# A change to a kernel

A Trainium2 kernel in Tile. Each change is traced through the code before it is run; then its result is given, and at the end why.

## The inputs

From the reference program:

~~~python
D_MODEL = 2048
BATCH = 1
SEQ = 256
DEPTH = 2
N_MIXERS = 2
N_FOX = (DEPTH + 1) // 2
N_SWA = DEPTH // 2
Q_BLOCK = 128
FOX_HEADS = 16
FOX_HEAD_DIM = D_MODEL // FOX_HEADS
FOX_WIDTH = FOX_HEADS * FOX_HEAD_DIM
SWA_HEAD_DIM = 64
SWA_Q_HEADS = D_MODEL // SWA_HEAD_DIM
SWA_KV_HEADS = SWA_Q_HEADS // 8
SWA_GROUP = SWA_Q_HEADS // SWA_KV_HEADS
SWA_WINDOW = 128
ROPE_THETA = 500000.0
ROPE_DIM = SWA_HEAD_DIM // 4
D_FF = 5632
CONV_WIDTH = 3
DEEPNORM_ALPHA = (2.0 * DEPTH) ** 0.25
DEEPNORM_BETA = (8.0 * DEPTH) ** -0.25
LN_EPS = 1e-5
ADA_SCALE = 0.2
MAX_POS_OFFSET = 4096
kernel_name = "hybrid_fox_swa_sink_convffn_deepnorm_adaln"
_drawn_inputs = setup_inputs
def setup_inputs(seed: int = 0) -> dict:
    key = jax.random.key(seed)
    ks = jax.random.split(key, 20)
    f32 = jnp.float32
    n = lambda k, shape, s: (jax.random.normal(k, shape, f32) * s)
    D = D_MODEL
    x = n(ks[0], (BATCH, SEQ, D), 1.0)
    c = n(ks[1], (BATCH, D), 1.0)
    offset = jax.random.randint(ks[2], (BATCH, 1), 0, MAX_POS_OFFSET, dtype=jnp.int32)
    positions = (offset + jnp.arange(SEQ, dtype=jnp.int32)[None, :]).astype(jnp.int32)
    fox_w_in = n(ks[3], (N_FOX, D, 3 * FOX_WIDTH + FOX_HEADS), D ** -0.5)
    fox_b_f = n(ks[4], (N_FOX, FOX_HEADS), 0.1)
    fox_w_o = n(ks[5], (N_FOX, FOX_WIDTH, D), FOX_WIDTH ** -0.5 * DEEPNORM_BETA)
    swa_w_in = n(ks[6], (N_SWA, D, (SWA_Q_HEADS + 2 * SWA_KV_HEADS) * SWA_HEAD_DIM), D ** -0.5)
    swa_sinks = n(ks[7], (N_SWA, SWA_Q_HEADS), 0.5)
    swa_w_o = n(ks[8], (N_SWA, SWA_Q_HEADS * SWA_HEAD_DIM, D), (SWA_Q_HEADS * SWA_HEAD_DIM) ** -0.5 * DEEPNORM_BETA)
    ada_w = n(ks[9], (DEPTH, D, 6 * D), ADA_SCALE * D ** -0.5)
    ada_b = n(ks[10], (DEPTH, 6 * D), 0.02)
    ffn_w_up = n(ks[11], (DEPTH, D, 2 * D_FF), D ** -0.5)
    ffn_conv_w = n(ks[12], (DEPTH, CONV_WIDTH, 2 * D_FF), CONV_WIDTH ** -0.5)
    ffn_conv_b = n(ks[13], (DEPTH, 2 * D_FF), 0.02)
    ffn_w_down = n(ks[14], (DEPTH, D_FF, D), D_FF ** -0.5 * DEEPNORM_BETA)
    ln_mix_g = 1.0 + n(ks[15], (DEPTH, D), 0.02)
    ln_mix_b = n(ks[16], (DEPTH, D), 0.02)
    ln_ffn_g = 1.0 + n(ks[17], (DEPTH, D), 0.02)
    ln_ffn_b = n(ks[18], (DEPTH, D), 0.02)
    return {"x": x, "c": c, "positions": positions,
            "fox_w_in": fox_w_in, "fox_b_f": fox_b_f, "fox_w_o": fox_w_o,
            "swa_w_in": swa_w_in, "swa_sinks": swa_sinks, "swa_w_o": swa_w_o,
            "ada_w": ada_w, "ada_b": ada_b,
            "ffn_w_up": ffn_w_up, "ffn_conv_w": ffn_conv_w, "ffn_conv_b": ffn_conv_b, "ffn_w_down": ffn_w_down,
            "ln_mix_g": ln_mix_g, "ln_mix_b": ln_mix_b, "ln_ffn_g": ln_ffn_g, "ln_ffn_b": ln_ffn_b}
def setup_inputs(seed=0):
    import zlib
    import numpy as np
    out = dict(_drawn_inputs(seed))
    spreads = {}
    factors = {'fox_b_f': 6.275, 'swa_sinks': 8.0, 'ada_b': 2.834, 'ffn_conv_b': 6.378}
    for name, (base, spread) in spreads.items():
        noise = np.random.default_rng([zlib.crc32(name.encode()), seed]).standard_normal(out[name].shape)
        drawn = base * np.exp(spread * noise) if base else spread * noise
        out[name] = __import__('jax').numpy.asarray(drawn.astype(out[name].dtype))
    for name, factor in factors.items():
        out[name] = (out[name] * factor).astype(out[name].dtype)
    return out
~~~

## The kernel

This version passes the check below. Parts that the changes do not touch are left out, as marked.

~~~python
import math
from contextlib import ExitStack
import numpy as np
import concourse.bass as bass
import concourse.tile as tile
from concourse import mybir
from concourse._compat import with_exitstack
F32 = mybir.dt.float32
F32R = mybir.dt.float32r
I32 = mybir.dt.int32
AF = mybir.ActivationFunctionType
ALU = mybir.AluOpType
AX = mybir.AxisListType
P = 128
D = 2048
S = 256
NT = S // P
KC = D // P
DEPTH = 2
FH = 16
FW = 2048
SQ = 32
SKV = 4
SG = SQ // SKV
DH2 = 64
DFF = 5632
CW = 3
ALPHA = (2.0 * DEPTH) ** 0.25
EPS = 1e-5
ROPE_DIM = 16
ROPE_THETA = 500000.0
NEG = -1.0e30
WB = 512
UK = 4
@with_exitstack
def hybrid_trunk(ctx: ExitStack, tc: tile.TileContext, a: dict, out: bass.AP):
    nc = tc.nc
    f32 = lambda t: t.bitcast(F32)
    cst = ctx.enter_context(tc.tile_pool(name="cst", bufs=1))
    wp = ctx.enter_context(tc.tile_pool(name="wp", bufs=5))
    hl = ctx.enter_context(tc.tile_pool(name="hl", bufs=4))
    gp = ctx.enter_context(tc.tile_pool(name="gp", bufs=21))
    tp = ctx.enter_context(tc.tile_pool(name="tp", bufs=4))
    sp = ctx.enter_context(tc.tile_pool(name="sp", bufs=4))
    psp = ctx.enter_context(tc.tile_pool(name="psp", bufs=8, space=bass.MemoryType.PSUM))
    def wtile(name="w"):
        return wp.tile([P, UK, WB], F32, tag="w", name=name)
    def gtile(name="g"):
        return gp.tile([P, 2, S], F32R, tag="g", name=name)
    def ttile(name="t"):
        return tp.tile([P, 2 * S], F32, tag="t", name=name)
    def bank(name="sm"):
        return psp.tile([P, 512], F32, tag="ps", name=name)
    def w_banks():
        return [bank("ws").rearrange("p (a s) -> p a s", a=2) for _ in range(2)]
    def x_banks():
        return [bank("xs") for _ in range(NT)]
    def mm(o, lhsT, rhs, start=False, stop=False, **kw):
        nc.tensor.matmul(o, lhsT, rhs, start=start, stop=stop, **kw)
    def split(h, l, src):
        nc.scalar.copy(h, src)
        nc.vector.tensor_tensor(l, src, f32(h), op=ALU.subtract)
    def split_v(h, l, src):
        nc.vector.tensor_copy(h, src)
        nc.vector.tensor_tensor(l, src, f32(h), op=ALU.subtract)
    rows0 = ttile("rows0").rearrange("p (a b) -> p a b", b=P)
    NADA = 6 * KC
# ... lines 68 to 70 left out
    ident = cst.tile([P, P], F32, name="ident")
# ... lines 72 to 74 left out
    identr = cst.tile([P, P], F32R, name="identr")
    nc.vector.tensor_copy(identr, ident)
    ones = cst.tile([P, P], F32, name="ones")
# ... lines 78 to 84 left out
    mask = cst.tile([P, 2, P], F32R, name="mask")
    nc.vector.tensor_copy(mask, m0)
    sel = cst.tile([P, 2, FH], F32, name="sel")
# ... lines 88 to 92 left out
    x = cst.tile([P, NT, D], F32, name="x")
    csil = cst.tile([KC, P], F32, name="csil")
    nc.scalar.activation(csil, rows0[:KC, 0, :], AF.Silu)
    cact = cst.tile([P, KC], F32, name="cact")
# ... lines 97 to 99 left out
    acol = cst.tile([P, DEPTH, NADA], F32, name="acol")
# ... lines 101 to 103 left out
    NF = 2 * DFF // P
    HR = ROPE_DIM // 2
    lcol = cst.tile([P, 4, DEPTH, KC], F32, name="lcol")
    ccol = cst.tile([P, DEPTH, CW + 1, NF], F32, name="ccol")
    sink = cst.tile([P, SQ], F32, name="sink")
    nsink = cst.tile([P, SQ], F32, name="nsink")
    sint = cst.tile([P, NT, HR], F32, name="sint")
    cost = cst.tile([P, NT, HR], F32, name="cost")
# ... lines 112 to 115 left out
        for q, nm in enumerate(("ln_mix_g", "ln_mix_b", "ln_ffn_g", "ln_ffn_b")):
# ... lines 117 to 138 left out
    def rotary():
        nc.sync.dma_start(sink, a["swa_sinks"][0].partition_broadcast(P))
        posr = cst.tile([NT, P], I32, name="posr")
        nc.sync.dma_start(posr, a["positions"].rearrange("b (t p) -> (b t) p", p=P))
        yield
        nc.vector.tensor_scalar_mul(nsink, sink, -1.0)
        posf = cst.tile([NT, P], F32, name="posf")
        nc.vector.tensor_copy(posf, posr)
        yield
        pt = bank()
        nc.tensor.transpose(pt[:, :NT], posf, ident[:NT, :NT])
        yield
        posc = cst.tile([P, NT], F32, name="posc")
        nc.vector.tensor_copy(posc, pt[:, :NT])
        inv = [float(np.float32(ROPE_THETA ** (-2.0 * i / ROPE_DIM))) for i in range(HR)]
        ang = cst.tile([P, NT, HR], F32, name="ang")
        for i in range(HR):
            nc.vector.tensor_scalar_mul(ang[:, :, i], posc, inv[i])
        nturn = cst.tile([P, NT, HR], F32, name="nturn")
        nint = cst.tile([P, NT, HR], I32, name="nint")
        nc.vector.tensor_scalar_mul(nturn, ang, 1.0 / (2.0 * math.pi))
        nc.vector.tensor_copy(nint, nturn)
        nc.vector.tensor_copy(nturn, nint)
        c1 = 6.28125
        c2 = float(np.float32(np.floor((2 * math.pi - c1) * 2 ** 21) / 2 ** 21))
        c3 = 2 * math.pi - c1 - c2
        for cc in (c1, c2, c3):
            nc.vector.scalar_tensor_tensor(ang, nturn, -cc, ang, op0=ALU.mult, op1=ALU.add)
        PI = float(np.nextafter(np.float32(math.pi), np.float32(0)))
        nc.vector.tensor_scalar(ang, ang, PI, -PI, op0=ALU.min, op1=ALU.max)
        nc.vector.scalar_tensor_tensor(nturn, ang, -1.0, ang, op0=ALU.mult, op1=ALU.max)
        nc.vector.tensor_scalar(nturn, nturn, -1.0, 0.5 * math.pi, op0=ALU.mult, op1=ALU.add)
        yield
        nc.scalar.activation(sint, ang, AF.Sin)
        nc.scalar.activation(cost, nturn, AF.Sin)
    feeds, post = [], []
    def defer(gen):
        post.append(gen)
    def run_post():
        for g in list(post):
            if next(g, post) is post:
                post.remove(g)
    def flush():
        while post:
            run_post()
    def halve(w2):
        h = hl.tile([P, 2, WB], F32R, tag="wh", name="wh")
        l = hl.tile([P, 2, WB], F32R, tag="wl", name="wl")
        split(h, l, w2)
        return h, l
    def stream(wsrc, row0, col, ks, use):
        for u in range(0, len(ks), UK):
            kk = ks[u:u + UK]
            r0 = (row0 + kk[0]) * P
            w = wtile()
            nc.sync.dma_start(w[:, :len(kk), :],
                              wsrc[r0:r0 + len(kk) * P, col:col + WB].rearrange("(k p) f -> p k f", p=P))
            for j in range(0, len(kk), 2):
                if feeds:
                    feeds.pop(0)()
                h, l = halve(w[:, j:j + 2, :])
                run_post()
                use(kk[j], h, l)
                tick()
    def x_mm(ps, kc, h, l, stat, last):
        for i in range(2):
            for t in range(NT):
                xh, xl = stat(kc + i, t)
                mm(ps[t], xh, h[:, i, :], start=kc + i == 0)
                mm(ps[t], xh, l[:, i, :])
                mm(ps[t], xl, h[:, i, :], stop=kc + i == last)
    def w_mm(ps, kc, h, l, last=KC - 1):
        for i in range(2):
            for f in range(4):
# ... lines 213 to 216 left out
                mm(o, wl, hH[:, kc + i, :], stop=kc + i == last, skip_group_check=True)
    def x_stationary(wsrc, col, k0, nk, stat):
        ps = x_banks()
        stream(wsrc, k0, col, list(range(nk)), lambda kc, h, l: x_mm(ps, kc, h, l, stat, nk - 1))
        return ps
    def w_stationary(wsrc, col):
        ps = w_banks()
        stream(wsrc, 0, col, list(range(KC)), lambda kc, h, l: w_mm(ps, kc, h, l))
        return ps
    bg = {"wait": [], "run": [], "n": 0, "at": 0, "gap": 1, "lag": 1}
    def later(gens):
        bg["wait"].extend(gens)
    def step():
        bg["n"] += 1
        for e in list(bg["run"]):
            e[1] += 1
            if e[1] % bg["lag"] == 0 and next(e[0], bg) is bg:
                bg["run"].remove(e)
        if bg["wait"] and bg["n"] >= bg["at"]:
            g = bg["wait"].pop(0)
            bg["at"] = bg["n"] + bg["gap"]
            if next(g, bg) is not bg:
                bg["run"].append([g, 0])
    def drain():
        while bg["wait"] or bg["run"]:
            step()
    def tick():
        ada_tick()
        if not feeds:
            step()
    cols = {}
    gates = {}
    ada_list = [(0, 2), (0, 3), (0, 4), (0, 5), (1, 0), (1, 1), (1, 3), (1, 2), (1, 4), (1, 5)]
    ada = {"gen": None, "debt": 0.0, "rate": 0.0, "gate_free": True}
    def ada_vector(l, v):
        acc = cst.tile([P, D], F32, tag="acc", name="acc")
        if v % 3 == 2:
            nc.gpsimd.memset(acc, 0.0)
            nc.sync.dma_start(acc[0:1, :], a["ada_b"][l:l + 1, v * D:(v + 1) * D])
        for k in range(KC):
            w = wp.tile([P, D], F32, tag="w", name="wa")
            nc.sync.dma_start(w, a["ada_w"][l, k * P:(k + 1) * P, v * D:(v + 1) * D])
            if k == 0 and v % 3 != 2:
                nc.vector.tensor_scalar_mul(acc, w, cact[:, 0:1])
            else:
                nc.vector.scalar_tensor_tensor(acc, w, cact[:, k:k + 1], acc, op0=ALU.mult, op1=ALU.add)
            yield
        if v % 3 == 2:
            while not ada["gate_free"]:
                yield
            ada["gate_free"] = False
            g = cst.tile([P, D], F32, tag="gate", name="gate")
            for j in range(D // 512):
# ... lines 270 to 274 left out
        else:
# ... lines 276 to 279 left out
            cv = cst.tile([P, KC], F32, tag=f"cv{v}", name="cv")
# ... lines 281 to 290 left out
    def ada_tick():
        ada["debt"] += ada["rate"]
        while ada["debt"] >= 1.0:
            ada["debt"] -= 1.0
            ada_step()
    def ada_need(l, v):
        while (l, v) not in cols and (l, v) not in gates:
            ada_step()
    hH = cst.tile([P, KC, S], F32R, name="hH")
    hL = cst.tile([P, KC, S], F32R, name="hL")
    def mod_turn(k):
        ps = bank()
# ... lines 303 to 313 left out
    def hstat(kc, t):
        return hH[:, kc, t * P:(t + 1) * P], hL[:, kc, t * P:(t + 1) * P]
    def modulate(G, B, norm):
        def feed(k):
            if k % 4 == 0:
                norm(k // 4)
            mod_pair(G, B, k, mod_turn(k))
        feeds.extend([lambda k=k: feed(k) for k in range(0, KC, 2)])
        for _ in range(2):
            feeds.pop(0)()
    def opening(halves, proj):
        CB = 2 * P
        for v in range(2):
            cols[0, v] = cst.tile([P, KC], F32, tag=f"cv{v}", name="cv")
        def sums(cb, v, acc, ps):
            for hf in range(2):
                w = wp.tile([P, KC // 2, CB], F32, tag="w", name="wo")
                r0 = hf * (D // 2)
                nc.sync.dma_start(w, a["ada_w"][0, r0:r0 + D // 2, v * D + cb * CB:v * D + (cb + 1) * CB]
                                  .rearrange("(k p) f -> p k f", p=P))
                for k in range(KC // 2):
                    kc = hf * (KC // 2) + k
                    if k >= KC // 2 - 1:
                        for j in range(2):
                            c = 2 * v + j
                            mm(ps[:, c:c + 1], w[:, k, j * P:(j + 1) * P], cact[:, kc:kc + 1],
                               start=c == 0 and kc == KC // 2 - 1, skip_group_check=True)
                    elif kc < 2:
                        nc.vector.tensor_scalar_mul(acc[:, v, k % 2, :], w[:, k, :], cact[:, kc:kc + 1])
                    else:
                        nc.vector.scalar_tensor_tensor(acc[:, v, k % 2, :], w[:, k, :], cact[:, kc:kc + 1],
                                                       acc[:, v, k % 2, :], op0=ALU.mult, op1=ALU.add)
        accs = cst.tile([P, D], F32, tag="acc", name="oacc").rearrange("p (c v q f) -> p c v q f", c=2, v=2, q=2)
        for cb in range(D // CB + 1):
# ... lines 348 to 369 left out
    stats = cst.tile([P, NT, D // 512, nc.vector.BN_STATS_DIM], F32, name="stats")
    mhalf = cst.tile([P, 1], F32, name="mhalf")
    nc.gpsimd.memset(mhalf, -0.5)
    def residual(ps, d, gate, last):
        for t in range(NT):
            tmp = ttile()
            nc.vector.tensor_tensor(tmp, ps[t], gate[:, d * 512:(d + 1) * 512], op=ALU.mult)
            xs = x[:, t, d * 512:(d + 1) * 512]
            nc.vector.tensor_tensor(xs, xs, tmp, op=ALU.add)
            if last:
                nc.vector.bn_stats(stats[:, t, d, :], xs)
            yield
    def moments():
        mvs = []
        for t in range(NT):
            mv = sp.tile([P, 2], F32, tag="mv", name="mv")
            nc.vector.bn_aggr(mv, stats[:, t].rearrange("p a b -> p (a b)"))
            rs = sp.tile([P, 1], F32, tag="rs", name="rs")
            nc.gpsimd.tensor_scalar_add(rs, mv[:, 1:2], EPS)
            nc.gpsimd.tensor_tensor(rs, rs, mhalf, op=ALU.pow)
            mvs.append((mv, rs))
        return mvs
    def normaliser():
        mvs = moments()
        def chunk(d):
            for t in range(NT):
                xs = x[:, t, d * 512:(d + 1) * 512]
                nc.vector.tensor_scalar(xs, xs, mvs[t][0][:, 0:1], mvs[t][1], op0=ALU.subtract, op1=ALU.mult)
        return chunk
    def ln_rows(name, l):
        gb = wp.tile([P, D], F32, tag="w", name="lng")
        bb = wp.tile([P, D], F32, tag="w", name="lnb")
        nc.sync.dma_start(gb, a[name + "_g"][l].partition_broadcast(P))
        nc.sync.dma_start(bb, a[name + "_b"][l].partition_broadcast(P))
        return gb, bb
    def affine(name, l):
        gb, bb = ln_rows(name, l)
        yield
        for d in range(D // 512):
            c = slice(d * 512, (d + 1) * 512)
            for t in range(NT):
                nc.vector.scalar_tensor_tensor(x[:, t, c], x[:, t, c], ALPHA, gb[:, c], op0=ALU.mult, op1=ALU.mult)
                nc.vector.scalar_tensor_tensor(x[:, t, c], bb[:, c], ALPHA, x[:, t, c], op0=ALU.mult, op1=ALU.add)
                yield
    def scaled():
        for d in range(D // 512):
            nc.scalar.mul(x[:, :, d * 512:(d + 1) * 512], x[:, :, d * 512:(d + 1) * 512], ALPHA)
            yield
    def merged(l, v, lng, lnb, ll):
        sh, sc = cols[l, v], cols[l, v + 1]
        G = sp.tile([P, KC], F32, tag="G", name="G")
        B = sp.tile([P, KC], F32, tag="B", name="B")
        nc.vector.tensor_tensor(G, sc, lcol[:, lng, ll, :], op=ALU.mult)
        nc.vector.tensor_tensor(B, sc, lcol[:, lnb, ll, :], op=ALU.mult)
        nc.vector.tensor_tensor(B, B, sh, op=ALU.add)
        return G, B
    def probs(S_ps, skc=None, nskc=None):
        regs = ((0, P), (P, 3 * P))
        nm = sp.tile([P, 2], F32, tag="nm", name="nm")
        for r, (b, e) in enumerate(regs):
            nc.vector.tensor_reduce(nm[:, r:r + 1], S_ps[:, b:e], axis=AX.X, op=ALU.max, negate=True)
        if skc is not None:
            nc.vector.tensor_scalar_min(nm, nm, nskc)
        pr = tp.tile([P, 3 * P], F32, tag="pr", bufs=2, name="pr")
        ss = sp.tile([P, 2], F32, tag="ss", name="ss")
        for r, (b, e) in enumerate(regs):
            nc.scalar.activation(pr[:, b:e], S_ps[:, b:e], AF.Exp, bias=nm[:, r:r + 1],
                                 accum_out=ss[:, r:r + 1])
        if skc is not None:
            es = sp.tile([P, 2], F32, tag="es", name="es")
            nc.scalar.activation(es, nm, AF.Exp, bias=skc)
            nc.vector.tensor_tensor(ss, ss, es, op=ALU.add)
        nc.vector.reciprocal(ss, ss)
        for r, (b, e) in enumerate(regs):
            nc.vector.tensor_scalar_mul(pr[:, b:e], pr[:, b:e], ss[:, r:r + 1])
        return pr
    def attend(scores, o_halves, v, sinks=()):
        sps = bank("S")
        scores(sps)
        yield
        pr = probs(sps, *sinks)
        yield
        tps = bank("T")
        for b in range(3):
            nc.tensor.transpose(tps[:, b * P:(b + 1) * P], pr[:, b * P:(b + 1) * P], ident)
        yield
        pT = f32(gtile("pT")).rearrange("p a b -> p (a b)")[:, :3 * P]
        nc.scalar.copy(pT, tps[:, :3 * P])
        yield
        ops = bank("o")
        for b, (d0, s0, s1) in enumerate(((0, 0, 2 * P), (P, 2 * P, 3 * P))):
            mm(ops[:, d0:S], v(b), pT[:, s0:s1], start=b == 0, stop=b == 1, skip_group_check=True)
        yield
        rr, oh, ol = o_halves()
        split(oh, ol, ops[rr, :S])
    def o_tile(kc):
        if kc >= KC - 4:
            return hH[:, kc, :], hL[:, kc, :]
        g = gtile("oT")
        return g[:, 0, :], g[:, 1, :]
    def out_proj(oT, full, w_o, l):
        def stat(kc, t):
            while kc not in full:
                step()
            return oT[kc][0][:, t * P:(t + 1) * P], oT[kc][1][:, t * P:(t + 1) * P]
        ps = {d: x_banks() for d in range(2)}
        def part(d, ks):
            stream(w_o, 0, d * WB, ks, lambda kc, h, l_: x_mm(ps[d], kc, h, l_, stat, KC - 1))
        for ks in (range(0, 8), range(8, 12)):
            for d in range(2):
                part(d, list(ks))
        ada_need(l, 2)
        for d in range(D // WB):
            if d < 2:
                part(d, list(range(12, KC)))
            else:
                ps[d] = x_banks()
                part(d, list(range(KC)))
            defer(residual(ps[d], d, gates[l, 2], True))
        flush()
        ada["gate_free"] = True
    def fox(l, j):
        w_in, w_o = a["fox_w_in"][j], a["fox_w_o"][j]
        scale = float(P) ** -0.5
        A0 = cst.tile([P, S], F32, name="A0")
        Bm = cst.tile([P, S], F32R, name="Bm")
        bfc = cst.tile([P, 1], F32, name="bfc")
        nc.gpsimd.memset(bfc, 0.0)
        for b in range(4):
            nc.sync.dma_start(bfc[32 * b:32 * b + FH, :], a["fox_b_f"][j:j + 1].rearrange("l h -> h l"))
        wf = wp.tile([P, KC, FH], F32, tag="w", name="wf")
# ... lines 501 to 538 left out
        ready = []
        oT, full = {}, set()
        def evac_v(ps, V, then=None):
            for t in range(NT):
                v = f32(gtile("v")).rearrange("p a b -> p (a b)")
                nc.scalar.copy(v, ps[t])
                V.append(v)
                yield
            if then is not None:
                later(then)
        def evac_qk(ps, part, qk):
            for b in range(2):
                th, tl = gtile("qh"), gtile("ql")
                if part == 0:
                    o = ttile().rearrange("p (j s) -> p j s", j=2)
                    nc.scalar.mul(o, ps[b], scale)
                    split_v(th, tl, o)
                else:
                    split(th, tl, ps[b])
                qk.append((th, tl))
                yield
        def head(blk, hh, q, k, V):
            h = blk * 4 + hh
            assert ready
            qh, ql = (i[:, hh % 2, :] for i in q[hh // 2])
            kh, kl = (i[:, hh % 2, :] for i in k[hh // 2])
            A = tp.tile([P, S], F32R, tag="A", bufs=2, name="A")
            nc.vector.tensor_scalar(A, A0, sel[:, 0, h:h + 1], sel[:, 1, h:h + 1],
                                    op0=ALU.mult, op1=ALU.add)
            yield
            def scores(sps):
                for r in range(2):
                    o = sps[:, r * P:(r + 1) * P + r * P]
                    qs = slice(r * P, (r + 1) * P)
                    ks = slice(0, (r + 1) * P)
                    mm(o, A[:, qs], Bm[:, ks], start=True, skip_group_check=True)
                    mm(o, qh[:, qs], kh[:, ks], skip_group_check=True)
                    mm(o, qh[:, qs], kl[:, ks], skip_group_check=True)
                    mm(o, ql[:, qs], kh[:, ks], skip_group_check=True)
                    mm(sps[:, 2 * r * P:(2 * r + 1) * P], identr, mask[:, 1, :], stop=True,
                       skip_group_check=True)
            def o_halves():
                oT[h] = o_tile(h)
                full.add(h)
                return slice(0, P), oT[h][0], oT[h][1]
            hs = slice(hh * P, (hh + 1) * P)
            yield from attend(scores, o_halves, lambda b: V[b][:, hs])
        pq, pk, pv = w_banks(), w_banks(), x_banks()
        def first_halves(k):
            rows = slice(k * P, (k + 2) * P)
            wa, wb = wtile(), wtile()
            ws = (wa[:, 0:2, :], wa[:, 2:4, :], wb[:, 0:2, :])
            for w2, col in zip(ws, (0, FW, 2 * FW)):
                nc.sync.dma_start(w2, w_in[rows, col:col + WB].rearrange("(k p) f -> p k f", p=P))
            return [halve(w2) for w2 in ws]
        def first_block(k, hs):
            w_mm(pq, k, *hs[0])
            w_mm(pk, k, *hs[1])
            x_mm(pv, k, *hs[2], hstat, KC - 1)
        opening(first_halves, first_block)
        later([forget(), columns(), rotary(), scaled()])
        ada["rate"] = 0.55
        for blk in range(4):
            q, k, V = [], [], []
            if blk > 0:
                pq = w_stationary(w_in, blk * WB)
            defer(evac_qk(pq, 0, q))
            if blk > 0:
                pk = w_stationary(w_in, FW + blk * WB)
            defer(evac_qk(pk, 1, k))
            if blk > 0:
                pv = x_stationary(w_in, 2 * FW + blk * WB, 0, KC, hstat)
            defer(evac_v(pv, V, [head(blk, hh, q, k, V) for hh in range(4)]))
        out_proj(oT, full, w_o, l)
    def rope(t, buf, nh):
        t1, t2, t3 = (tp.tile([P, SG, HR], F32, tag=n, bufs=1, name=n)[:, :nh, :] for n in ("r1", "r2", "r3"))
        a1, a2 = buf[:, :, 0:HR], buf[:, :, HR:2 * HR]
        cs = cost[:, t:t + 1, :].broadcast_to([P, nh, HR])
        sn = sint[:, t:t + 1, :].broadcast_to([P, nh, HR])
        nc.vector.tensor_tensor(t1, a1, sn, op=ALU.mult)
        nc.vector.tensor_tensor(t2, a2, sn, op=ALU.mult)
        nc.vector.tensor_tensor(t3, a1, cs, op=ALU.mult)
        nc.vector.tensor_tensor(a2, a2, cs, op=ALU.mult)
        nc.vector.tensor_tensor(a1, t3, t2, op=ALU.subtract)
        nc.vector.tensor_tensor(a2, a2, t1, op=ALU.add)
    def swa(l, j):
        w_in, w_o = a["swa_w_in"][j], a["swa_w_o"][j]
        KOFF = SQ * DH2
        kT = [[gtile("kT") for _ in range(SKV // 2)] for _ in range(2)]
        V = [f32(gtile("V")).rearrange("p a (h u d) -> p (a h) u d", h=2, u=2) for _ in range(NT)]
        oT, full = {}, set()
        def evac_kv(t, ps):
            kv = ttile("kv")
            nc.scalar.copy(kv, ps)
            kk = kv[:, 0:SKV * DH2].rearrange("p (h d) -> p h d", d=DH2)
            vv = kv[:, SKV * DH2:].rearrange("p (h d) -> p h d", d=DH2)
            rope(t, kk, SKV)
            kd = ttile("kd")
            kdv = kd.rearrange("p (h u d) -> p h u d", u=2, d=DH2)
            for dup in range(2):
                nc.scalar.copy(kdv[:, :, dup, :], kk)
            yield
            for dup in range(2):
                nc.scalar.copy(V[t][:, :, dup, :], vv)
            kp = bank("kp")
            for h in range(SKV):
                nc.tensor.transpose(kp[:, h * P:(h + 1) * P], kd[:, h * P:(h + 1) * P], ident)
            kpv = kp.rearrange("p (h s) -> p h s", s=P)
            yield
            for b in range(SKV // 2):
                split(kT[0][b][:, :, t * P:(t + 1) * P], kT[1][b][:, :, t * P:(t + 1) * P],
                      kpv[:, 2 * b:2 * b + 2, :])
        def evac_q(g, ps):
            qs_, qT = [], []
            for t in range(NT):
                qb = ttile("qb")
                nc.scalar.mul(qb, ps[t], DH2 ** -0.5)
                rope(t, qb.rearrange("p (h d) -> p h d", d=DH2), SG)
                qs_.append(qb)
            yield
            qps = []
            for pp in range(2):
                qp = bank("qp")
                for jj in range(2):
                    for t in range(NT):
                        pr = 2 * pp + jj
                        nc.tensor.transpose(qp[:, (2 * jj + t) * P:(2 * jj + t + 1) * P],
                                            qs_[t][:, pr * P:(pr + 1) * P], ident)
                qps.append(qp)
            yield
            for pp in range(2):
                th, tl = gtile("qh"), gtile("ql")
                split(th, tl, qps[pp].rearrange("p (j s) -> p j s", j=2))
                qT.append((th, tl))
            later([head(g, e, qT) for e in range(SG)])
        def head(g, e, qT):
            h = g * SG + e
            pr = e // 2
            qh, ql = (q[:, pr % 2, :] for q in qT[pr // 2])
            rr = slice((e % 2) * DH2, (e % 2 + 1) * DH2)
            kh, kl = (kT[i][g // 2][rr, g % 2, :] for i in range(2))
            def scores(sps):
                for r in range(2):
                    o = sps[:, r * P:(r + 1) * P + r * P]
                    qs = slice(r * P, (r + 1) * P)
                    ks = slice(0, (r + 1) * P)
                    mk = mask[:, 1, :] if r == 0 else mask.rearrange("p a b -> p (a b)")
                    mm(o, identr, mk, start=True, skip_group_check=True)
                    mm(o, qh[rr, qs], kh[:, ks], skip_group_check=True)
                    mm(o, qh[rr, qs], kl[:, ks], skip_group_check=True)
                    mm(o, ql[rr, qs], kh[:, ks], stop=True, skip_group_check=True)
            def o_halves():
                kc = h // 2
                if e % 2 == 0:
                    oT[kc] = o_tile(kc)
                else:
                    full.add(kc)
                return rr, oT[kc][0][rr, :], oT[kc][1][rr, :]
            vd = lambda v: v[:, g].rearrange("p u d -> p (u d)")
            yield from attend(scores, o_halves, lambda b: vd(V[b]),
                              (sink[:, h:h + 1], nsink[:, h:h + 1]))
        ps = x_stationary(w_in, KOFF, 0, KC, hstat)
        for t in range(NT):
            defer(evac_kv(t, ps[t]))
        for g in range(SKV):
            ps = x_stationary(w_in, g * WB, 0, KC, hstat)
            defer(evac_q(g, ps))
        out_proj(oT, full, w_o, l)
    def conv_ffn(l):
        w_up, w_dn = a["ffn_w_up"][l], a["ffn_w_down"][l]
        NB = DFF // WB
        cw = lambda j, f: ccol[:, l, j, f:f + 1]
        def conv(pf, f):
            u = tp.tile([P, S], F32, tag="u", bufs=3, name="u")
            nc.scalar.activation(u, pf, AF.Identity, bias=cw(CW, f), scale=cw(2, f))
            nc.vector.scalar_tensor_tensor(u[:, 1:], pf[:, :S - 1], cw(1, f), u[:, 1:],
                                           op0=ALU.mult, op1=ALU.add)
            nc.vector.scalar_tensor_tensor(u[:, 2:], pf[:, :S - 2], cw(0, f), u[:, 2:],
                                           op0=ALU.mult, op1=ALU.add)
            return u
        def evac(ps, f0, then):
            u = None
            for f in range(5):
                v = conv(ps[f // 2][:, f % 2, :], f0 + f) if f < 4 else None
                if u is not None:
                    then(f - 1, u)
                u = v
                yield
        def silu(sil):
            def f_(f, u):
                nc.scalar.activation(sil[f // 2][:, (f % 2) * S:(f % 2 + 1) * S], u, AF.Silu)
            return f_
        def gated(sil, gT):
            def f_(f, u):
                nc.vector.tensor_tensor(u, u, sil[f // 2][:, (f % 2) * S:(f % 2 + 1) * S], op=ALU.mult)
                g = gtile("gT")
                split(g[:, 0, :], g[:, 1, :], u)
                gT.append(g)
            return f_
        sbs = [(0, 4), (4, 8), (8, NB)]
        for si, (b0, b1) in enumerate(sbs):
            gT = []
            for b in range(b0, b1):
                ps = w_stationary(w_up, b * WB)
                sil = [ttile("sil") for _ in range(2)]
                defer(evac(ps, b * 4, silu(sil)))
                ps = w_stationary(w_up, DFF + b * WB)
                defer(evac(ps, DFF // P + b * 4, gated(sil, gT)))
            def stat(kc, t):
                while kc >= len(gT):
                    run_post()
                return gT[kc][:, 0, t * P:(t + 1) * P], gT[kc][:, 1, t * P:(t + 1) * P]
            if si == 0:
                drain()
            ada_need(l, 5)
            for d in range(D // WB):
                ps = x_stationary(w_dn, d * WB, b0 * 4, (b1 - b0) * 4, stat)
                defer(residual(ps, d, gates[l, 5], si == len(sbs) - 1))
        flush()
        ada["gate_free"] = True
    for l in range(DEPTH):
        if l > 0:
            ada_need(l, 0)
            ada_need(l, 1)
            modulate(*merged(l, 0, 2, 3, l - 1), normaliser())
            later([affine("ln_ffn", l - 1)])
            ada["rate"] = 0.5
            swa(l, l // 2)
        else:
            fox(l, l // 2)
        ada_need(l, 3)
        ada_need(l, 4)
        modulate(*merged(l, 3, 0, 1, l), normaliser())
        later([affine("ln_mix", l)])
        ada["rate"] = (0.27, 0.3)[l]
        conv_ffn(l)
    gb, bb = ln_rows("ln_ffn", DEPTH - 1)
    mvs = moments()
    ov = out[0].rearrange("(t p) d -> p t d", p=P)
    for d in range(D // 512):
        c = slice(d * 512, (d + 1) * 512)
        for t in range(NT):
            mv, rs = mvs[t]
            nc.vector.scalar_tensor_tensor(x[:, t, c], x[:, t, c], mv[:, 0:1], gb[:, c],
                                           op0=ALU.subtract, op1=ALU.mult)
            nc.vector.scalar_tensor_tensor(x[:, t, c], x[:, t, c], rs, bb[:, c], op0=ALU.mult, op1=ALU.add)
        nc.sync.dma_start(ov[:, :, c], x[:, :, c])
_INS = ["x", "c", "positions", "fox_w_in", "fox_b_f", "fox_w_o", "swa_w_in", "swa_sinks", "swa_w_o",
        "ada_w", "ada_b", "ffn_w_up", "ffn_conv_w", "ffn_conv_b", "ffn_w_down",
        "ln_mix_g", "ln_mix_b", "ln_ffn_g", "ln_ffn_b"]
def kernel(**inputs):
# ... lines 790 to 796 left out
    for name in _INS:
        v = _np.ascontiguousarray(inputs[name])
        arrays[f"in_{name}_dram"] = v
        args[name] = nc.dram_tensor(f"in_{name}_dram", v.shape, _mybir.dt.from_np(v.dtype),
                                    kind="ExternalInput").ap()
    out = nc.dram_tensor("out_0_dram", (1, S, D), F32, kind="ExternalOutput").ap()
# ... lines 803 to 807 left out
~~~

## The check

Each version is built for the chip and then run in the instruction-level simulator with its race detector on. The run must end, and the outputs must be finite and agree with the reference within bounds. A version can fail by a data race, a semaphore race, a deadlock, NaN or inf, wrong values, a read of memory that it has not written, or a refusal by the build. The simulator fills memory that was never written with NaN and refuses most reads of bytes that still belong to an earlier tile. Tile gives a tile its slot at its first write; tiles of one tag take their slots in the order in which the code first writes them, while other ready work may be reordered; a deadlock over slots is found when the kernel is built. The race detector takes semaphore waits and drains, with what follows from them, as order. Queue order serves between TensorE's matmuls and transposes, except in the row-tile case below; on another engine it does not order a compute instruction's write after an earlier compute instruction's read, whatever the distance. It also counts as data races, when nothing orders them, two engines on one PSUM bank and 32-partition quadrant, reads included; two matmuls from different row tiles of one tiling mode into one bank and quadrant; and two Pool instructions in which different Q7 cores both read or both write the same 16 partitions, the cores being counted from each operand's start partition. A wait on an engine's compute instruction covers its earlier compute instructions. Most reads of SBUF or PSUM bytes last written under another tensor's name are refused, padding included.

## Change 1, to the kernel above

~~~diff
--- before.py
+++ after.py
@@ -35,16 +35,18 @@
 @with_exitstack
 def hybrid_trunk(ctx: ExitStack, tc: tile.TileContext, a: dict, out: bass.AP):
     nc = tc.nc
+    if []:
+        ctx.enter_context(tc.manual_schedule(engines={getattr(mybir.EngineType, e) for e in []}))
     f32 = lambda t: t.bitcast(F32)
     cst = ctx.enter_context(tc.tile_pool(name="cst", bufs=1))
-    wp = ctx.enter_context(tc.tile_pool(name="wp", bufs=5))
+    wp = ctx.enter_context(tc.tile_pool(name="wp", bufs=10))
     hl = ctx.enter_context(tc.tile_pool(name="hl", bufs=4))
-    gp = ctx.enter_context(tc.tile_pool(name="gp", bufs=21))
+    gp = ctx.enter_context(tc.tile_pool(name="gp", bufs=24))
     tp = ctx.enter_context(tc.tile_pool(name="tp", bufs=4))
     sp = ctx.enter_context(tc.tile_pool(name="sp", bufs=4))
     psp = ctx.enter_context(tc.tile_pool(name="psp", bufs=8, space=bass.MemoryType.PSUM))
     def wtile(name="w"):
-        return wp.tile([P, UK, WB], F32, tag="w", name=name)
+        return wp.tile([P, 2, WB], F32, tag="w", name=name)
     def gtile(name="g"):
         return gp.tile([P, 2, S], F32R, tag="g", name=name)
     def ttile(name="t"):
@@ -57,6 +59,9 @@
         return [bank("xs") for _ in range(NT)]
     def mm(o, lhsT, rhs, start=False, stop=False, **kw):
         nc.tensor.matmul(o, lhsT, rhs, start=start, stop=stop, **kw)
+    def pin(ins, on=True):
+        if on:
+            tc.keep_in_program_order(ins)
     def split(h, l, src):
         nc.scalar.copy(h, src)
         nc.vector.tensor_tensor(l, src, f32(h), op=ALU.subtract)
@@ -171,7 +176,15 @@
         yield
         nc.scalar.activation(sint, ang, AF.Sin)
         nc.scalar.activation(cost, nturn, AF.Sin)
-    feeds, post = [], []
+    feeds, post, work = [], [], []
+    def then(fn):
+        work.append(fn)
+        if len(work) == 1 and not ahead[0]:
+            settle()
+    ahead = [0]
+    def settle(left=0):
+        while work and (ahead[0] > left or not left):
+            work.pop(0)()
     def defer(gen):
         post.append(gen)
     def run_post():
@@ -184,22 +197,25 @@
     def halve(w2):
         h = hl.tile([P, 2, WB], F32R, tag="wh", name="wh")
         l = hl.tile([P, 2, WB], F32R, tag="wl", name="wl")
-        split(h, l, w2)
+        pin(nc.scalar.copy(h, w2), False)
+        pin(nc.vector.tensor_tensor(l, w2, f32(h), op=ALU.subtract), False)
         return h, l
     def stream(wsrc, row0, col, ks, use):
-        for u in range(0, len(ks), UK):
-            kk = ks[u:u + UK]
-            r0 = (row0 + kk[0]) * P
+        for kc in ks[::2]:
+            r0 = (row0 + kc) * P
             w = wtile()
-            nc.sync.dma_start(w[:, :len(kk), :],
-                              wsrc[r0:r0 + len(kk) * P, col:col + WB].rearrange("(k p) f -> p k f", p=P))
-            for j in range(0, len(kk), 2):
-                if feeds:
-                    feeds.pop(0)()
-                h, l = halve(w[:, j:j + 2, :])
+            pin(nc.sync.dma_start(w, wsrc[r0:r0 + 2 * P, col:col + WB].rearrange("(k p) f -> p k f", p=P)), True)
+            if feeds:
+                feeds.pop(0)()
+            h, l = halve(w)
+            def go(kc=kc, h=h, l=l):
+                ahead[0] -= 1
                 run_post()
-                use(kk[j], h, l)
+                use(kc, h, l)
                 tick()
+            ahead[0] += 1
+            work.append(go)
+            settle(2)
     def x_mm(ps, kc, h, l, stat, last):
         for i in range(2):
             for t in range(NT):
@@ -254,13 +270,15 @@
             nc.gpsimd.memset(acc, 0.0)
             nc.sync.dma_start(acc[0:1, :], a["ada_b"][l:l + 1, v * D:(v + 1) * D])
         for k in range(KC):
-            w = wp.tile([P, D], F32, tag="w", name="wa")
-            nc.sync.dma_start(w, a["ada_w"][l, k * P:(k + 1) * P, v * D:(v + 1) * D])
-            if k == 0 and v % 3 != 2:
-                nc.vector.tensor_scalar_mul(acc, w, cact[:, 0:1])
-            else:
-                nc.vector.scalar_tensor_tensor(acc, w, cact[:, k:k + 1], acc, op0=ALU.mult, op1=ALU.add)
-            yield
+            for c in range(0, D, D // 2):
+                w = wtile("wa").rearrange("p a f -> p (a f)")
+                pin(nc.sync.dma_start(w, a["ada_w"][l, k * P:(k + 1) * P, v * D + c:v * D + c + D // 2]), True)
+                ac = acc[:, c:c + D // 2]
+                if k == 0 and v % 3 != 2:
+                    pin(nc.vector.tensor_scalar_mul(ac, w, cact[:, 0:1]), True)
+                else:
+                    pin(nc.vector.scalar_tensor_tensor(ac, w, cact[:, k:k + 1], ac, op0=ALU.mult, op1=ALU.add), True)
+                yield
         if v % 3 == 2:
             while not ada["gate_free"]:
                 yield
@@ -326,18 +344,18 @@
         for v in range(2):
             cols[0, v] = cst.tile([P, KC], F32, tag=f"cv{v}", name="cv")
         def sums(cb, v, acc, ps):
-            for hf in range(2):
-                w = wp.tile([P, KC // 2, CB], F32, tag="w", name="wo")
-                r0 = hf * (D // 2)
-                nc.sync.dma_start(w, a["ada_w"][0, r0:r0 + D // 2, v * D + cb * CB:v * D + (cb + 1) * CB]
+            QK = 1024 // CB
+            for kq in range(0, KC, QK):
+                w = wp.tile([P, QK, CB], F32, tag="w", name="wo")
+                nc.sync.dma_start(w, a["ada_w"][0, kq * P:(kq + QK) * P, v * D + cb * CB:v * D + (cb + 1) * CB]
                                   .rearrange("(k p) f -> p k f", p=P))
-                for k in range(KC // 2):
-                    kc = hf * (KC // 2) + k
-                    if k >= KC // 2 - 1:
+                for k in range(QK):
+                    kc = kq + k
+                    if kc % 8 >= 8 - 1:
                         for j in range(2):
                             c = 2 * v + j
                             mm(ps[:, c:c + 1], w[:, k, j * P:(j + 1) * P], cact[:, kc:kc + 1],
-                               start=c == 0 and kc == KC // 2 - 1, skip_group_check=True)
+                               start=c == 0 and kc == 8 - 1, skip_group_check=True)
                     elif kc < 2:
                         nc.vector.tensor_scalar_mul(acc[:, v, k % 2, :], w[:, k, :], cact[:, kc:kc + 1])
                     else:
@@ -397,10 +415,12 @@
                 nc.vector.tensor_scalar(xs, xs, mvs[t][0][:, 0:1], mvs[t][1], op0=ALU.subtract, op1=ALU.mult)
         return chunk
     def ln_rows(name, l):
-        gb = wp.tile([P, D], F32, tag="w", name="lng")
-        bb = wp.tile([P, D], F32, tag="w", name="lnb")
-        nc.sync.dma_start(gb, a[name + "_g"][l].partition_broadcast(P))
-        nc.sync.dma_start(bb, a[name + "_b"][l].partition_broadcast(P))
+        gb, bb = [], []
+        for c in range(0, D, D // 2):
+            for b, nm in ((gb, "_g"), (bb, "_b")):
+                w = wtile("ln")
+                nc.sync.dma_start(w.rearrange("p a f -> p (a f)"), a[name + nm][l, c:c + D // 2].partition_broadcast(P))
+                b += [w[:, 0, :], w[:, 1, :]]
         return gb, bb
     def affine(name, l):
         gb, bb = ln_rows(name, l)
@@ -408,8 +428,8 @@
         for d in range(D // 512):
             c = slice(d * 512, (d + 1) * 512)
             for t in range(NT):
-                nc.vector.scalar_tensor_tensor(x[:, t, c], x[:, t, c], ALPHA, gb[:, c], op0=ALU.mult, op1=ALU.mult)
-                nc.vector.scalar_tensor_tensor(x[:, t, c], bb[:, c], ALPHA, x[:, t, c], op0=ALU.mult, op1=ALU.add)
+                nc.vector.scalar_tensor_tensor(x[:, t, c], x[:, t, c], ALPHA, gb[d], op0=ALU.mult, op1=ALU.mult)
+                nc.vector.scalar_tensor_tensor(x[:, t, c], bb[d], ALPHA, x[:, t, c], op0=ALU.mult, op1=ALU.add)
                 yield
     def scaled():
         for d in range(D // 512):
@@ -430,7 +450,7 @@
             nc.vector.tensor_reduce(nm[:, r:r + 1], S_ps[:, b:e], axis=AX.X, op=ALU.max, negate=True)
         if skc is not None:
             nc.vector.tensor_scalar_min(nm, nm, nskc)
-        pr = tp.tile([P, 3 * P], F32, tag="pr", bufs=2, name="pr")
+        pr = f32(gtile("pr")).rearrange("p a b -> p (a b)")[:, :3 * P]
         ss = sp.tile([P, 2], F32, tag="ss", name="ss")
         for r, (b, e) in enumerate(regs):
             nc.scalar.activation(pr[:, b:e], S_ps[:, b:e], AF.Exp, bias=nm[:, r:r + 1],
@@ -441,9 +461,9 @@
             nc.vector.tensor_tensor(ss, ss, es, op=ALU.add)
         nc.vector.reciprocal(ss, ss)
         for r, (b, e) in enumerate(regs):
-            nc.vector.tensor_scalar_mul(pr[:, b:e], pr[:, b:e], ss[:, r:r + 1])
+            nc.scalar.mul(pr[:, b:e], pr[:, b:e], ss[:, r:r + 1])
         return pr
-    def attend(scores, o_halves, v, sinks=()):
+    def attend(scores, o_halves, rr, v, sinks=()):
         sps = bank("S")
         scores(sps)
         yield
@@ -458,9 +478,9 @@
         yield
         ops = bank("o")
         for b, (d0, s0, s1) in enumerate(((0, 0, 2 * P), (P, 2 * P, 3 * P))):
-            mm(ops[:, d0:S], v(b), pT[:, s0:s1], start=b == 0, stop=b == 1, skip_group_check=True)
-        yield
-        rr, oh, ol = o_halves()
+            mm(ops[rr, d0:S], v(b), pT[:, s0:s1], start=b == 0, stop=b == 1, skip_group_check=True)
+        yield
+        oh, ol = o_halves()
         split(oh, ol, ops[rr, :S])
     def o_tile(kc):
         if kc >= KC - 4:
@@ -473,26 +493,27 @@
                 step()
             return oT[kc][0][:, t * P:(t + 1) * P], oT[kc][1][:, t * P:(t + 1) * P]
         ps = {d: x_banks() for d in range(2)}
+        then(lambda: ada.update(rate=(1.2, 1.0)[l]))
         def part(d, ks):
             stream(w_o, 0, d * WB, ks, lambda kc, h, l_: x_mm(ps[d], kc, h, l_, stat, KC - 1))
         for ks in (range(0, 8), range(8, 12)):
             for d in range(2):
                 part(d, list(ks))
-        ada_need(l, 2)
+        then(lambda: ada_need(l, 2))
         for d in range(D // WB):
             if d < 2:
                 part(d, list(range(12, KC)))
             else:
                 ps[d] = x_banks()
                 part(d, list(range(KC)))
-            defer(residual(ps[d], d, gates[l, 2], True))
+            then(lambda d=d: defer(residual(ps[d], d, gates[l, 2], True)))
+        settle()
         flush()
         ada["gate_free"] = True
     def fox(l, j):
         w_in, w_o = a["fox_w_in"][j], a["fox_w_o"][j]
         scale = float(P) ** -0.5
-        A0 = cst.tile([P, S], F32, name="A0")
-        Bm = cst.tile([P, S], F32R, name="Bm")
+        A0, Bm = cst.tile([P, S], F32, name="A0"), gtile("Bm")[:, 0, :]
         bfc = cst.tile([P, 1], F32, name="bfc")
         nc.gpsimd.memset(bfc, 0.0)
         for b in range(4):
@@ -550,9 +571,8 @@
             for b in range(2):
                 th, tl = gtile("qh"), gtile("ql")
                 if part == 0:
-                    o = ttile().rearrange("p (j s) -> p j s", j=2)
-                    nc.scalar.mul(o, ps[b], scale)
-                    split_v(th, tl, o)
+                    nc.scalar.mul(th, ps[b], scale)
+                    nc.vector.scalar_tensor_tensor(tl, ps[b], scale, f32(th), op0=ALU.mult, op1=ALU.subtract)
                 else:
                     split(th, tl, ps[b])
                 qk.append((th, tl))
@@ -562,7 +582,7 @@
             assert ready
             qh, ql = (i[:, hh % 2, :] for i in q[hh // 2])
             kh, kl = (i[:, hh % 2, :] for i in k[hh // 2])
-            A = tp.tile([P, S], F32R, tag="A", bufs=2, name="A")
+            A = gtile("A")[:, 0, :]
             nc.vector.tensor_scalar(A, A0, sel[:, 0, h:h + 1], sel[:, 1, h:h + 1],
                                     op0=ALU.mult, op1=ALU.add)
             yield
@@ -580,14 +600,13 @@
             def o_halves():
                 oT[h] = o_tile(h)
                 full.add(h)
-                return slice(0, P), oT[h][0], oT[h][1]
+                return oT[h]
             hs = slice(hh * P, (hh + 1) * P)
-            yield from attend(scores, o_halves, lambda b: V[b][:, hs])
+            yield from attend(scores, o_halves, slice(0, P), lambda b: V[b][:, hs])
         pq, pk, pv = w_banks(), w_banks(), x_banks()
         def first_halves(k):
             rows = slice(k * P, (k + 2) * P)
-            wa, wb = wtile(), wtile()
-            ws = (wa[:, 0:2, :], wa[:, 2:4, :], wb[:, 0:2, :])
+            ws = [wtile() for _ in range(3)]
             for w2, col in zip(ws, (0, FW, 2 * FW)):
                 nc.sync.dma_start(w2, w_in[rows, col:col + WB].rearrange("(k p) f -> p k f", p=P))
             return [halve(w2) for w2 in ws]
@@ -597,18 +616,18 @@
             x_mm(pv, k, *hs[2], hstat, KC - 1)
         opening(first_halves, first_block)
         later([forget(), columns(), rotary(), scaled()])
-        ada["rate"] = 0.55
+        ada["rate"] = 1.2
         for blk in range(4):
             q, k, V = [], [], []
             if blk > 0:
                 pq = w_stationary(w_in, blk * WB)
-            defer(evac_qk(pq, 0, q))
+            then(lambda ps=pq, q=q: defer(evac_qk(ps, 0, q)))
             if blk > 0:
                 pk = w_stationary(w_in, FW + blk * WB)
-            defer(evac_qk(pk, 1, k))
+            then(lambda ps=pk, k=k: defer(evac_qk(ps, 1, k)))
             if blk > 0:
                 pv = x_stationary(w_in, 2 * FW + blk * WB, 0, KC, hstat)
-            defer(evac_v(pv, V, [head(blk, hh, q, k, V) for hh in range(4)]))
+            then(lambda ps=pv, V=V, hs=[head(blk, hh, q, k, V) for hh in range(4)]: defer(evac_v(ps, V, hs)))
         out_proj(oT, full, w_o, l)
     def rope(t, buf, nh):
         t1, t2, t3 = (tp.tile([P, SG, HR], F32, tag=n, bufs=1, name=n)[:, :nh, :] for n in ("r1", "r2", "r3"))
@@ -625,21 +644,20 @@
         w_in, w_o = a["swa_w_in"][j], a["swa_w_o"][j]
         KOFF = SQ * DH2
         kT = [[gtile("kT") for _ in range(SKV // 2)] for _ in range(2)]
-        V = [f32(gtile("V")).rearrange("p a (h u d) -> p (a h) u d", h=2, u=2) for _ in range(NT)]
+        Vg = f32(gtile("V"))
+        V = [Vg[:, t, :] for t in range(NT)]
         oT, full = {}, set()
         def evac_kv(t, ps):
             kv = ttile("kv")
             nc.scalar.copy(kv, ps)
             kk = kv[:, 0:SKV * DH2].rearrange("p (h d) -> p h d", d=DH2)
-            vv = kv[:, SKV * DH2:].rearrange("p (h d) -> p h d", d=DH2)
             rope(t, kk, SKV)
             kd = ttile("kd")
             kdv = kd.rearrange("p (h u d) -> p h u d", u=2, d=DH2)
             for dup in range(2):
                 nc.scalar.copy(kdv[:, :, dup, :], kk)
             yield
-            for dup in range(2):
-                nc.scalar.copy(V[t][:, :, dup, :], vv)
+            nc.scalar.copy(V[t], kv[:, SKV * DH2:])
             kp = bank("kp")
             for h in range(SKV):
                 nc.tensor.transpose(kp[:, h * P:(h + 1) * P], kd[:, h * P:(h + 1) * P], ident)
@@ -693,16 +711,16 @@
                     oT[kc] = o_tile(kc)
                 else:
                     full.add(kc)
-                return rr, oT[kc][0][rr, :], oT[kc][1][rr, :]
-            vd = lambda v: v[:, g].rearrange("p u d -> p (u d)")
-            yield from attend(scores, o_halves, lambda b: vd(V[b]),
+                return oT[kc][0][rr, :], oT[kc][1][rr, :]
+            yield from attend(scores, o_halves, rr, lambda b: V[b][:, g * DH2:(g + 1) * DH2],
                               (sink[:, h:h + 1], nsink[:, h:h + 1]))
         ps = x_stationary(w_in, KOFF, 0, KC, hstat)
         for t in range(NT):
-            defer(evac_kv(t, ps[t]))
+            then(lambda t=t, ps=ps: defer(evac_kv(t, ps[t])))
+        then(lambda: ada.update(rate=0.2))
         for g in range(SKV):
             ps = x_stationary(w_in, g * WB, 0, KC, hstat)
-            defer(evac_q(g, ps))
+            then(lambda g=g, ps=ps: defer(evac_q(g, ps)))
         out_proj(oT, full, w_o, l)
     def conv_ffn(l):
         w_up, w_dn = a["ffn_w_up"][l], a["ffn_w_down"][l]
@@ -724,6 +742,7 @@
                     then(f - 1, u)
                 u = v
                 yield
+                yield
         def silu(sil):
             def f_(f, u):
                 nc.scalar.activation(sil[f // 2][:, (f % 2) * S:(f % 2 + 1) * S], u, AF.Silu)
@@ -735,25 +754,30 @@
                 split(g[:, 0, :], g[:, 1, :], u)
                 gT.append(g)
             return f_
-        sbs = [(0, 4), (4, 8), (8, NB)]
+        sbs = [(0, 6), (6, NB)]
         for si, (b0, b1) in enumerate(sbs):
             gT = []
+            then(lambda: ada.update(rate=(0.54, 0.4)[l]))
             for b in range(b0, b1):
                 ps = w_stationary(w_up, b * WB)
                 sil = [ttile("sil") for _ in range(2)]
-                defer(evac(ps, b * 4, silu(sil)))
+                then(lambda ps=ps, b=b, sil=sil: defer(evac(ps, b * 4, silu(sil))))
                 ps = w_stationary(w_up, DFF + b * WB)
-                defer(evac(ps, DFF // P + b * 4, gated(sil, gT)))
-            def stat(kc, t):
+                then(lambda ps=ps, b=b, sil=sil, gT=gT: defer(evac(ps, DFF // P + b * 4, gated(sil, gT))))
+            def stat(kc, t, gT=gT):
                 while kc >= len(gT):
                     run_post()
                 return gT[kc][:, 0, t * P:(t + 1) * P], gT[kc][:, 1, t * P:(t + 1) * P]
-            if si == 0:
-                drain()
-            ada_need(l, 5)
+            def ready(si=si):
+                if si == 0:
+                    drain()
+                ada_need(l, 5)
+                ada["rate"] = (0.8, 0.4)[l]
+            then(ready)
             for d in range(D // WB):
                 ps = x_stationary(w_dn, d * WB, b0 * 4, (b1 - b0) * 4, stat)
-                defer(residual(ps, d, gates[l, 5], si == len(sbs) - 1))
+                then(lambda ps=ps, d=d, si=si: defer(residual(ps, d, gates[l, 5], si == len(sbs) - 1)))
+        settle()
         flush()
         ada["gate_free"] = True
     for l in range(DEPTH):
@@ -762,7 +786,7 @@
             ada_need(l, 1)
             modulate(*merged(l, 0, 2, 3, l - 1), normaliser())
             later([affine("ln_ffn", l - 1)])
-            ada["rate"] = 0.5
+            ada["rate"] = 1.0
             swa(l, l // 2)
         else:
             fox(l, l // 2)
@@ -770,7 +794,6 @@
         ada_need(l, 4)
         modulate(*merged(l, 3, 0, 1, l), normaliser())
         later([affine("ln_mix", l)])
-        ada["rate"] = (0.27, 0.3)[l]
         conv_ffn(l)
     gb, bb = ln_rows("ln_ffn", DEPTH - 1)
     mvs = moments()
@@ -779,9 +802,9 @@
         c = slice(d * 512, (d + 1) * 512)
         for t in range(NT):
             mv, rs = mvs[t]
-            nc.vector.scalar_tensor_tensor(x[:, t, c], x[:, t, c], mv[:, 0:1], gb[:, c],
+            nc.vector.scalar_tensor_tensor(x[:, t, c], x[:, t, c], mv[:, 0:1], gb[d],
                                            op0=ALU.subtract, op1=ALU.mult)
-            nc.vector.scalar_tensor_tensor(x[:, t, c], x[:, t, c], rs, bb[:, c], op0=ALU.mult, op1=ALU.add)
+            nc.vector.scalar_tensor_tensor(x[:, t, c], x[:, t, c], rs, bb[d], op0=ALU.mult, op1=ALU.add)
         nc.sync.dma_start(ov[:, :, c], x[:, :, c])
 _INS = ["x", "c", "positions", "fox_w_in", "fox_b_f", "fox_w_o", "swa_w_in", "swa_sinks", "swa_w_o",
         "ada_w", "ada_b", "ffn_w_up", "ffn_conv_w", "ffn_conv_b", "ffn_w_down",
~~~

### Trace

1. Inventory, in diff order.
- `if []:` is dead code. `wp` goes from 5 slots of 8 KiB to 10 of 4 KiB, `gp` from 21 to 24 slots of 2 KiB.
- `pin` is new. `work`, `ahead`, `then` and `settle` form a queue in front of `post`.
- `stream` loads pairs and runs each `go` late.
- `ada_vector` works in halves of 1024 columns. `sums` uses four chunks per load.
- `ln_rows` returns lists of 512-column slices.
- `pr`, `A` and `Bm` move to tag `g`. The probability scaling moves to ScalarE. `attend` writes `ops[rr, ...]`.
- `out_proj`, `fox`, `swa` and `conv_ffn` defer through `then`. `evac_qk` drops its temporary.
- `V` in `swa` is one tile. The conv `evac` yields twice per trip. `sbs` becomes (0,6),(6,11). Ada rates change.

2. Space per partition. `wp` is 40 KiB before and after. `gp` gains 6 KiB. `pr` gives back 3 KiB, `A` 2 KiB and `Bm` 1 KiB. The net is zero, so the build has the same total.

3. Does the queue keep order? On the first trip ahead=1, the second 2, the third 3, and `settle(2)` pops the oldest `go`. A `then` item behind a stream's last `go` is popped just before the next stream's first `go`, since `ahead` is still 3 there. At blk 0 `work` is empty and `ahead` is 0, so each `then` runs at once, as the old `defer` did. No work item calls `then`. Both `out_proj` and `conv_ffn` end in `settle()`, where `not left` is true and everything runs. Order holds.

4. Late binding. The lambdas carry `ps=pq, q=q`, `V=V`, `gT=gT`, `si=si`, `d=d`. In `part`, `d` is that call's own parameter. `head` is a generator, so `q[hh // 2]` is evaluated after the evacuations have filled the lists. In `conv_ffn.evac` and `evac_v`, `then` is the parameter. Closed.

5. `hl`, 4 slots per tag. When halves n are written, n-1 and n-2 are unused, so three are live. `opening` also holds three from `first_halves`. It fits.

6. Feeds. `modulate` runs two at once; the stream pops the feed for k=4 before the halves of kc=0. Uses come later than before relative to feeds, so `hH` is written first. `tick` starts `affine` only with `feeds` empty, after every `mod_turn` is issued. That is safe for `x`.

7. `sums`: CB=256 gives QK=4 and a 4 KiB tile. kc = 7 and 15 go to the matmul as k=7 did in both old halves; the start flag falls on kc=7, c=0. Since kq is even, `k % 2` still equals kc % 2, and kc 0 and 1 initialise. The sums are unchanged. In `ada_vector` both halves initialise at k=0, or use the memset and bias row.

8. `ln_rows`: `b += [...]` mutates `gb` and `bb` in place. The lists end as four slices, columns 0, 512, 1024, 1536, matching `gb[d]`. Four of ten `w` slots are held during `affine`; that leaves six to streams and ada.

9. Does tag `g` deadlock in fox? Block 2's heads start at go 3 of the next stream; head 3 issues its scores at tick 7, releasing all eight q/k tiles. Block 3's q tiles come at gos 9 and 10. At the peak: Bm 1, oT 12, q 4, k 4, V 2 = 23, one slot left. Heads 12 to 15 write A12, A13, pr12, A14, pr13, A15, pT12 in turn.

10. pr12 is written in code before the scores of head 13 free A13, so 25 tiles would be live in strict code order. Is that a cycle? The scores of 13 need A13, q, k and a bank, none depending on pr12, and they may be scheduled first. Then pr12 gets the slot and tps12 frees it; A14 is freed by sps14; pr13 by tps13; A15 by sps15, after which eight q/k tiles are free. The bank order sps12, sps13, tps12, sps14, tps13, sps15 agrees with this chain. The main stream holds two banks until go 9. oT 12 to 15 live in `hH`/`hL`, whose last reader was block 3's v stream. The chain closes.

11. Swa: kT 4, V 1, q 4, oT 12 make 21, three left. Head 7 issues scores at tick 10 and the next q tiles appear at go 11. `pr` and `pT` are short-lived. No cycle.

12. Conv: six blocks give 24 `gT` tiles for 24 slots. Bm and the oT tiles are dead by then, and `drain()` leaves no other user. The second part's first tile is written after all down-projection reads of the first part. The pair counts, 24 and 20 chunks, are even.

13. The extra yield: convs fall on gos 1, 3, 5, 7 and the last `then` on go 9, overlapping the next evacuation. `post` runs the older one first, so three `u` slots serve. Banks are last read at go 7, before the stream after next starts. Gated reads of `sil[0]` come two gos after the last silu write; the next block's silu starts later. `stat` calls `run_post` until the tile exists.

14. Ada. `ada_need(l, 2)` and `(l, 5)` run in queue order, and `gate_free` becomes true only after `flush()`. (0,5) waits for the end of the first `out_proj`, so in code (1,3) writes its `cv3` tile only after `merged(0, 3, ...)` has issued its reads. The body of `ada_step` is left out.

15. Operands. In `swa`, `mm(ops[rr, d0:S], v(b), ...)` has K=128 and M=64, output at partition 0 or 64, a legal column tile under the Trainium skill's TensorE page; in `fox`, `rr` is `slice(0, P)` and M=128. Its start clears the quadrants of `rr` only, which are all that `ops[rr, :S]` reads. The bias, max and exp regions are unchanged. `scalar_tensor_tensor(tl, ps[b], scale, f32(th), ...)` has one PSUM input, as the PSUM page requires, and reads `th`, so ScalarE's read of that bank is finished. It forms ps*scale - th, the intended low part. `scalar.mul` takes a `[P,1]` scale, which ScalarE supports.

16. V: both `Vg[:, t, :]` halves of 256 columns are written from `kv[:, 256:]`; head g reads 64 of them. `Bm` is written in the omitted lines of `fox`; its reads use the same name and slice.

17. `pin` orders stream and ada loads, and ada sums. Each waits only on earlier-coded work; the reordering needed in step 10 concerns TensorE and ScalarE, which are unpinned. What the builder does inside `keep_in_program_order` is not printed.

18. Forecast: no fault is found. The riskiest new access is `pr` in tag `g` with one slot free in fox; `mm(o, A[:, qs], Bm[:, ks], ...)` of the following head closes it, because it frees A without needing `pr`. A pass is expected.

Verdict before the run: it passes the check (chance of passing: 84 in 100).

### Result

The version passed the check.

## Why change 1 passed

A near version deadlocked:

~~~text
DeadlockException: Deadlock detected!
Tile acc_4756 (needed by I-4757, InstMemset from kernel.py::270) is waiting for a slot of tag 'acc' (without tag= or offset=, a tile's tag is its name) of pool 'cst' (bufs=1); all of that tag's slots are held by acc_3932.
Tile A_4293 (needed by I-4294, InstTensorScalarPtr from kernel.py::586) is waiting for a slot of tag 'g' of pool 'gp' (bufs=24); all of that tag's slots are held by A0_134, Bm_135, oT_2077, oT_2122, oT_2163, oT_2202, oT_2880, oT_2929, oT_2970, oT_3012, oT_3757, oT_3806, oT_3861, oT_3899, qh_3726, qh_3775, qh_4046, qh_4071, ql_3727, ql_3776, ql_4047, ql_4072, v_4232, v_4255.
[cut]
~~~

From that version to this one:

~~~diff
--- before.py
+++ after.py
@@ -514,5 +514,5 @@
         w_in, w_o = a["fox_w_in"][j], a["fox_w_o"][j]
         scale = float(P) ** -0.5
-        A0, Bm = f32(gtile("A0"))[:, 0, :], gtile("Bm")[:, 0, :]
+        A0, Bm = cst.tile([P, S], F32, name="A0"), gtile("Bm")[:, 0, :]
         bfc = cst.tile([P, 1], F32, name="bfc")
         nc.gpsimd.memset(bfc, 0.0)
~~~

The tightest place is tag `g` of `gp` during fox block 3. The message's list gives 12 `oT`, 8 `qh`/`ql` (`evac_qk` uses those names for q and k alike), 2 `v`, `Bm` and `A0`: 24 of 24 slots. `A_4293`, likely head 12's `A`, then has none. The q/k tiles are freed only after the block's heads issue their scores, and those read an `A`. The `oT` tiles have readers up to the last `x_banks()` pass of `out_proj`, which also needs heads 12 to 15. `A0` and `Bm` serve every remaining head. That is a cycle. The wait of `acc_4756`, needed by the memset I-4757, for the slot that `acc_3932` holds is likely a consequence.

`A0, Bm = cst.tile([P, S], F32, name="A0"), gtile("Bm")[:, 0, :]` leaves 23 long-lived tiles and one free slot. `A`, `pr` and `pT` can pass through it in first-write order, because `mm(o, A[:, qs], Bm[:, ks], start=True, skip_group_check=True)` frees `A` without needing the waiting `pr`, and the transposes free `pr`.

The deciding rule, from the check's description of Tile and the message, is that a tile takes its slot at first write and that a slot is reused only after its holder's last use. The passing build confirms that a legal order exists.

On a chip. No chip run of this version is shown, and a pass in the simulator leaves that open.

The trace in hindsight. The forecast was right. Steps 9 and 10 decided it: the count of 23 is exactly the message's 24 without `A0`, and the passing build needs the scores of head 13 to be scheduled before pr12, as step 10 has it.

Step 10 is false in "The main stream holds two banks until go 9". `part(d, list(ks))` with `range(0, 8)` makes four gos, so the two banks of d=1 are first written at go 5, and the stream holds four of eight from there. The slot argument survives.

The result settles the slot and bank doubts and whether `keep_in_program_order` blocks the build. Step 5 on `opening`, step 14 on `ada_step` and step 16 on who writes `Bm` rested on left-out lines.

To carry over. When per-head temporaries or constants move into a shared tile tag, count the long-lived tiles at the fullest block and check that at least one slot stays free for the tile whose reader releases the others, then follow first writes through that slot.
